# Start-up of the shared attention stage: order of the first loads, queue of the first bias load, and PE warm-up during the first tile

A Trainium2 kernel in raw Bass, reviewed for correctness before it was run.

## The reference

~~~python
import jax, jax.numpy as jnp
from jax import lax
import numpy as np
D_MODEL = 1024
BATCH = 1
SEQ = 2048
DEPTH = 1
DN_HEADS = 4
DN_HEAD_DIM = 128
DN_WIDTH = DN_HEADS * DN_HEAD_DIM
DN_CONV = 5
DN_CHUNK = 64
N_DIR = 2
SWA_Q_HEADS = 8
SWA_KV_HEADS = 2
SWA_HEAD_DIM = 64
SWA_WIDTH = SWA_Q_HEADS * SWA_HEAD_DIM
SWA_KV_WIDTH = SWA_KV_HEADS * SWA_HEAD_DIM
WINDOW = 128
BLOCK = 128
ROPE_THETA = 10000.0
EPS = 1e-6
MIX_WIDTH = DN_WIDTH + SWA_WIDTH
SPLITS = (DN_WIDTH, DN_WIDTH, DN_WIDTH, DN_WIDTH, N_DIR * DN_HEADS, N_DIR * DN_HEADS,
          SWA_WIDTH, SWA_KV_WIDTH, SWA_KV_WIDTH, SWA_WIDTH)
IN_WIDTH = 4 * DN_WIDTH + 2 * N_DIR * DN_HEADS + 2 * SWA_WIDTH + 2 * SWA_KV_WIDTH
def rms_norm(x, w):
    xf = x.astype(jnp.float32)
    y = xf * lax.rsqrt(jnp.mean(xf * xf, axis=-1, keepdims=True) + EPS)
    return (y * w.astype(jnp.float32)).astype(x.dtype)
def l2_norm(x):
    return x * lax.rsqrt(jnp.sum(x * x, axis=-1, keepdims=True) + EPS)
def rope_tables(seq, dim):
    inv_freq = ROPE_THETA ** (-jnp.arange(0, dim, 2, dtype=jnp.float32) / dim)
    ang = jnp.arange(seq, dtype=jnp.float32)[:, None] * inv_freq[None, :]
    ang = jnp.concatenate([ang, ang], axis=-1)
    return jnp.cos(ang), jnp.sin(ang)
def rotary(x, cos, sin):
    half = x.shape[-1] // 2
    rot = jnp.concatenate([-x[..., half:], x[..., :half]], axis=-1)
    return x * cos[:, None, :] + rot * sin[:, None, :]
def centred_depthwise_conv(x, w):
    pad = (w.shape[0] - 1) // 2
    return lax.conv_general_dilated(
        x, w[:, None, :].astype(x.dtype), window_strides=(1,), padding=[(pad, pad)],
        dimension_numbers=('NWC', 'WIO', 'NWC'), feature_group_count=x.shape[-1])
def gated_delta_rule_chunked(q, k, v, g, beta):
    b, t, h, dk = q.shape
    dv = v.shape[-1]
    c = DN_CHUNK
    n = t // c
    def to_chunks(a):
        return jnp.moveaxis(a.reshape(b, n, c, h, *a.shape[3:]), 3, 1)
    q, k, v, g, beta = (to_chunks(a) for a in (q, k, v, g, beta))
    g = jnp.cumsum(g, axis=-1)
    incl = jnp.tril(jnp.ones((c, c), dtype=bool))
    strict = jnp.tril(jnp.ones((c, c), dtype=bool), -1)
    decay = jnp.exp(jnp.where(incl, g[..., :, None] - g[..., None, :], -jnp.inf))
    k_beta = k * beta[..., None]
    m = jnp.where(strict, jnp.einsum('bhncd,bhnsd->bhncs', k_beta, k) * decay, 0.0)
    eye = jnp.eye(c, dtype=q.dtype)
    t_inv = lax.linalg.triangular_solve(eye + m, jnp.broadcast_to(eye, m.shape),
                                        left_side=True, lower=True, unit_diagonal=True)
    u = jnp.einsum('bhncs,bhnse->bhnce', t_inv, v * beta[..., None])
    w = jnp.einsum('bhncs,bhnsd->bhncd', t_inv, k_beta * jnp.exp(g)[..., None])
    a_intra = jnp.where(incl, jnp.einsum('bhncd,bhnsd->bhncs', q, k) * decay, 0.0)
    def step(state, inp):
        q_i, k_i, u_i, w_i, g_i, a_i = inp
        v_new = u_i - jnp.einsum('bhcd,bhde->bhce', w_i, state)
        o = (jnp.einsum('bhcd,bhde->bhce', q_i * jnp.exp(g_i)[..., None], state)
             + jnp.einsum('bhcs,bhse->bhce', a_i, v_new))
        g_last = g_i[..., -1]
        k_dec = k_i * jnp.exp(g_last[..., None] - g_i)[..., None]
        state = state * jnp.exp(g_last)[..., None, None] + jnp.einsum('bhcd,bhce->bhde', k_dec, v_new)
        return state, o
    xs = tuple(jnp.moveaxis(a, 2, 0) for a in (q, k, u, w, g, a_intra))
    state0 = jnp.zeros((b, h, dk, dv), dtype=q.dtype)
    _, o = lax.scan(step, state0, xs)
    o = jnp.moveaxis(o, 0, 2)
    return jnp.moveaxis(o, 1, 3).reshape(b, t, h, dv)
def gated_deltanet_bidir(q, k, v, beta_logit, decay_logit, conv_w, a_log, dt_bias):
    b, s, _ = q.shape
    qkv = jax.nn.silu(centred_depthwise_conv(jnp.concatenate([q, k, v], axis=-1), conv_w))
    q, k, v = jnp.split(qkv.astype(jnp.float32), 3, axis=-1)
    q = l2_norm(q.reshape(b, s, DN_HEADS, DN_HEAD_DIM)) * (DN_HEAD_DIM ** -0.5)
    k = l2_norm(k.reshape(b, s, DN_HEADS, DN_HEAD_DIM))
    v = v.reshape(b, s, DN_HEADS, DN_HEAD_DIM)
    beta = jax.nn.sigmoid(beta_logit.astype(jnp.float32).reshape(b, s, N_DIR, DN_HEADS))
    dl = decay_logit.astype(jnp.float32).reshape(b, s, N_DIR, DN_HEADS)
    g = -jnp.exp(a_log.astype(jnp.float32)) * jax.nn.softplus(dl + dt_bias.astype(jnp.float32))
    fwd = gated_delta_rule_chunked(q, k, v, g[:, :, 0], beta[:, :, 0])
    flip = lambda a: jnp.flip(a, axis=1)
    bwd = flip(gated_delta_rule_chunked(flip(q), flip(k), flip(v), flip(g[:, :, 1]), flip(beta[:, :, 1])))
    return fwd + bwd
def windowed_gqa_with_sinks(q, k, v, q_norm_w, k_norm_w, sinks):
    b, s, _ = q.shape
    nb = s // BLOCK
    nw = WINDOW // BLOCK
    span = BLOCK + 2 * WINDOW
    grp = SWA_Q_HEADS // SWA_KV_HEADS
    cos, sin = rope_tables(s, SWA_HEAD_DIM)
    q = rotary(rms_norm(q.astype(jnp.float32).reshape(b, s, SWA_Q_HEADS, SWA_HEAD_DIM), q_norm_w), cos, sin)
    k = rotary(rms_norm(k.astype(jnp.float32).reshape(b, s, SWA_KV_HEADS, SWA_HEAD_DIM), k_norm_w), cos, sin)
    v = v.astype(jnp.float32).reshape(b, s, SWA_KV_HEADS, SWA_HEAD_DIM)
    qb = q.reshape(b, nb, BLOCK, SWA_KV_HEADS, grp, SWA_HEAD_DIM)
    def band(a):
        ap = jnp.pad(a, ((0, 0), (WINDOW, WINDOW), (0, 0), (0, 0)))
        ab = ap.reshape(b, nb + 2 * nw, BLOCK, SWA_KV_HEADS, SWA_HEAD_DIM)
        return jnp.concatenate([ab[:, i:i + nb] for i in range(2 * nw + 1)], axis=2)
    kb, vb = band(k), band(v)
    scores = jnp.einsum('bnqhgd,bnkhd->bnhgqk', qb, kb) * (SWA_HEAD_DIM ** -0.5)
    q_pos = jnp.arange(nb)[:, None] * BLOCK + jnp.arange(BLOCK)[None, :]
    k_pos = jnp.arange(nb)[:, None] * BLOCK - WINDOW + jnp.arange(span)[None, :]
    rel = k_pos[:, None, :] - q_pos[:, :, None]
    valid = (jnp.abs(rel) <= WINDOW) & (k_pos[:, None, :] >= 0) & (k_pos[:, None, :] < s)
    scores = jnp.where(valid[None, :, None, None], scores, -jnp.inf)
    sink = sinks.astype(jnp.float32).reshape(SWA_KV_HEADS, grp)[None, None, :, :, None, None]
    mx = jnp.maximum(jnp.max(scores, axis=-1, keepdims=True), sink)
    p = jnp.exp(scores - mx)
    denom = jnp.sum(p, axis=-1, keepdims=True) + jnp.exp(sink - mx)
    out = jnp.einsum('bnhgqk,bnkhd->bnqhgd', p / denom, vb)
    return out.reshape(b, s, SWA_WIDTH)
def first_inputs(seed: int = 0) -> dict:
    key = jax.random.key(seed)
    ks = jax.random.split(key, 12)
    x = jax.random.normal(ks[0], (BATCH, SEQ, D_MODEL), jnp.float32)
    norm_w = 1.0 + 0.02 * jax.random.normal(ks[1], (DEPTH, D_MODEL), jnp.float32)
    w_in = jax.random.normal(ks[2], (DEPTH, D_MODEL, IN_WIDTH), jnp.float32) * D_MODEL ** -0.5
    dn_conv_w = jax.random.normal(ks[3], (DEPTH, DN_CONV, 3 * DN_WIDTH), jnp.float32) * DN_CONV ** -0.5
    dn_a_log = jnp.log(jax.random.uniform(ks[4], (DEPTH, N_DIR, DN_HEADS), jnp.float32, 1.0, 16.0))
    dt = jnp.exp(jax.random.uniform(ks[5], (DEPTH, N_DIR, DN_HEADS), jnp.float32,
                                    float(np.log(1e-3)), float(np.log(1e-1))))
    dn_dt_bias = dt + jnp.log(-jnp.expm1(-dt))
    dn_out_norm_w = 1.0 + 0.02 * jax.random.normal(ks[6], (DEPTH, DN_HEAD_DIM), jnp.float32)
    swa_q_norm_w = 1.0 + 0.02 * jax.random.normal(ks[7], (DEPTH, SWA_HEAD_DIM), jnp.float32)
    swa_k_norm_w = 1.0 + 0.02 * jax.random.normal(ks[8], (DEPTH, SWA_HEAD_DIM), jnp.float32)
    swa_sinks = jax.random.normal(ks[9], (DEPTH, SWA_Q_HEADS), jnp.float32)
    w_out = jax.random.normal(ks[10], (DEPTH, MIX_WIDTH, D_MODEL), jnp.float32) * MIX_WIDTH ** -0.5
    return {'x': x, 'norm_w': norm_w, 'w_in': w_in, 'dn_conv_w': dn_conv_w, 'dn_a_log': dn_a_log,
            'dn_dt_bias': dn_dt_bias, 'dn_out_norm_w': dn_out_norm_w, 'swa_q_norm_w': swa_q_norm_w,
            'swa_k_norm_w': swa_k_norm_w, 'swa_sinks': swa_sinks, 'w_out': w_out}
def first_block(x, norm_w, w_in, dn_conv_w, dn_a_log, dn_dt_bias, dn_out_norm_w,
              swa_q_norm_w, swa_k_norm_w, swa_sinks, w_out):
    b, s, _ = x.shape
    cuts = []
    acc = 0
    for width in SPLITS[:-1]:
        acc += width
        cuts.append(acc)
    for l in range(DEPTH):
        h = rms_norm(x, norm_w[l])
        proj = h @ w_in[l].astype(h.dtype)
        (dn_q, dn_k, dn_v, dn_z, dn_beta, dn_decay,
         sw_q, sw_k, sw_v, sw_z) = jnp.split(proj, cuts, axis=-1)
        dn = gated_deltanet_bidir(dn_q, dn_k, dn_v, dn_beta, dn_decay,
                                  dn_conv_w[l], dn_a_log[l], dn_dt_bias[l])
        dn = rms_norm(dn, dn_out_norm_w[l]).reshape(b, s, DN_WIDTH)
        dn = dn * jax.nn.silu(dn_z.astype(jnp.float32))
        sw = windowed_gqa_with_sinks(sw_q, sw_k, sw_v, swa_q_norm_w[l], swa_k_norm_w[l], swa_sinks[l])
        sw = sw * jax.nn.silu(sw_z.astype(jnp.float32))
        mix = jnp.concatenate([dn, sw], axis=-1).astype(x.dtype)
        x = x + mix @ w_out[l].astype(x.dtype)
    return x
CHUNK = 64
N_LEFT_CHUNKS = 8
BAND = (N_LEFT_CHUNKS + 1) * CHUNK
ATT_HEADS = 8
ATT_HEAD_DIM = 64
D_ATT = ATT_HEADS * ATT_HEAD_DIM
D_CONV = D_MODEL // 2
CONV_WIDTH = 3
MAX_REL = 128
N_REL = 2 * MAX_REL + 1
NEG_BIG = -1e30
IN_SIZES = (D_ATT, D_ATT, D_ATT, D_ATT, D_CONV, D_CONV, D_CONV, D_CONV, D_MODEL, D_MODEL)
IN_COLS = sum(IN_SIZES)
IN_SPLITS = tuple(int(s) for s in np.cumsum(IN_SIZES)[:-1])
def rmsnorm(x, g):
    xf = x.astype(jnp.float32)
    r = lax.rsqrt(jnp.mean(xf * xf, axis=-1, keepdims=True) + EPS)
    return (xf * r).astype(x.dtype) * g
def chunked_rel_attention(q, k, v, rel_bias):
    b, s, h, dh = q.shape
    nc = s // CHUNK
    qc = q.reshape(b, nc, CHUNK, h, dh)
    kc = k.reshape(b, nc, CHUNK, h, dh)
    vc = v.reshape(b, nc, CHUNK, h, dh)
    pad = ((0, 0), (N_LEFT_CHUNKS, 0), (0, 0), (0, 0), (0, 0))
    kp = jnp.pad(kc, pad)
    vp = jnp.pad(vc, pad)
    kb = jnp.concatenate([kp[:, j:j + nc] for j in range(N_LEFT_CHUNKS + 1)], axis=2)
    vb = jnp.concatenate([vp[:, j:j + nc] for j in range(N_LEFT_CHUNKS + 1)], axis=2)
    scale = ATT_HEAD_DIM ** -0.5
    scores = jnp.einsum('bcqhd,bckhd->bhcqk', qc, kb).astype(jnp.float32) * scale
    rel = np.arange(CHUNK)[:, None] + N_LEFT_CHUNKS * CHUNK - np.arange(BAND)[None, :]
    idx = np.clip(rel, -MAX_REL, MAX_REL) + MAX_REL
    bias = rel_bias[:, idx].astype(jnp.float32)
    kpos = np.arange(nc)[:, None] * CHUNK - N_LEFT_CHUNKS * CHUNK + np.arange(BAND)[None, :]
    valid = jnp.asarray(kpos >= 0)
    scores = jnp.where(valid[None, None, :, None, :], scores + bias[None, :, None], NEG_BIG)
    p = jax.nn.softmax(scores, axis=-1).astype(v.dtype)
    out = jnp.einsum('bhcqk,bckhd->bcqhd', p, vb)
    return out.reshape(b, s, h * dh)
def causal_depthwise_conv(u, w, bias):
    s = u.shape[1]
    up = jnp.pad(u, ((0, 0), (CONV_WIDTH - 1, 0), (0, 0)))
    return sum(w[t] * up[:, t:t + s] for t in range(CONV_WIDTH)) + bias
def second_inputs(seed: int = 0) -> dict:
    key = jax.random.key(seed)
    ks = jax.random.split(key, 12)
    f32 = jnp.float32
    x = jax.random.normal(ks[0], (BATCH, SEQ, D_MODEL), f32)
    norm_g = 1.0 + 0.05 * jax.random.normal(ks[1], (DEPTH, D_MODEL), f32)
    w_in = jax.random.normal(ks[2], (DEPTH, D_MODEL, IN_COLS), f32) * D_MODEL ** -0.5
    rel_bias = 0.2 * jax.random.normal(ks[3], (DEPTH, ATT_HEADS, N_REL), f32)
    w_att_out = jax.random.normal(ks[4], (DEPTH, D_ATT, D_MODEL), f32) * D_ATT ** -0.5
    conv_w = jax.random.normal(ks[5], (DEPTH, CONV_WIDTH, D_CONV), f32) * CONV_WIDTH ** -0.5
    conv_b = 0.02 * jax.random.normal(ks[6], (DEPTH, D_CONV), f32)
    w_conv_out = jax.random.normal(ks[7], (DEPTH, D_CONV, D_MODEL), f32) * D_CONV ** -0.5
    w_out = jax.random.normal(ks[8], (DEPTH, D_MODEL, D_MODEL), f32) * D_MODEL ** -0.5
    final_norm_g = 1.0 + 0.05 * jax.random.normal(ks[9], (D_MODEL,), f32)
    return {"x": x, "norm_g": norm_g, "w_in": w_in, "rel_bias": rel_bias,
            "w_att_out": w_att_out, "conv_w": conv_w, "conv_b": conv_b,
            "w_conv_out": w_conv_out, "w_out": w_out, "final_norm_g": final_norm_g}
def second_block(x, norm_g, w_in, rel_bias, w_att_out, conv_w, conv_b, w_conv_out, w_out, final_norm_g):
    b, s, _ = x.shape
    for l in range(DEPTH):
        h = rmsnorm(x, norm_g[l])
        proj = jnp.einsum('bsd,de->bse', h, w_in[l])
        q, k, v, z_att, gb, gc, u, z_conv, g_att, g_conv = jnp.split(proj, IN_SPLITS, axis=-1)
        att = chunked_rel_attention(q.reshape(b, s, ATT_HEADS, ATT_HEAD_DIM),
                                    k.reshape(b, s, ATT_HEADS, ATT_HEAD_DIM),
                                    v.reshape(b, s, ATT_HEADS, ATT_HEAD_DIM),
                                    rel_bias[l])
        y_att = jnp.einsum('bsc,cd->bsd', att * jax.nn.silu(z_att), w_att_out[l])
        vconv = causal_depthwise_conv(gc * u, conv_w[l], conv_b[l])
        y_conv = jnp.einsum('bsc,cd->bsd', gb * vconv * jax.nn.silu(z_conv), w_conv_out[l])
        m = jax.nn.sigmoid(g_att) * y_att + jax.nn.sigmoid(g_conv) * y_conv
        x = x + jnp.einsum('bsd,de->bse', m, w_out[l])
    return rmsnorm(x, final_norm_g)
def setup_inputs(seed=0):
    out = dict(first_inputs(seed))
    for name, value in second_inputs(seed + 1).items():
        if name != "x":
            out[name + "_2"] = value
    return out
def reference(
    x, norm_w, w_in, dn_conv_w, dn_a_log, dn_dt_bias, dn_out_norm_w, swa_q_norm_w, swa_k_norm_w,
    swa_sinks, w_out, norm_g_2, w_in_2, rel_bias_2, w_att_out_2, conv_w_2, conv_b_2,
    w_conv_out_2, w_out_2, final_norm_g_2,
):
    x = first_block(
        x, norm_w, w_in, dn_conv_w, dn_a_log, dn_dt_bias, dn_out_norm_w, swa_q_norm_w,
        swa_k_norm_w, swa_sinks, w_out,
    )
    return second_block(
        x, norm_g_2, w_in_2, rel_bias_2, w_att_out_2, conv_w_2, conv_b_2, w_conv_out_2, w_out_2,
        final_norm_g_2,
    )
_drawn_inputs = setup_inputs
def setup_inputs(seed=0):
    import zlib
    import numpy as np
    out = dict(_drawn_inputs(seed))
    spreads = {}
    factors = {'norm_w': 3.812,
     'dn_out_norm_w': 19.309,
     'swa_q_norm_w': 8.0,
     'swa_k_norm_w': 8.0,
     'swa_sinks': 8.0,
     'rel_bias_2': 64.0,
     'conv_b_2': 64.0,
     'norm_g_2': 8.0,
     'w_att_out_2': 5.694}
    for name, (base, spread) in spreads.items():
        noise = np.random.default_rng([zlib.crc32(name.encode()), seed]).standard_normal(out[name].shape)
        drawn = base * np.exp(spread * noise) if base else spread * noise
        out[name] = __import__('jax').numpy.asarray(drawn.astype(out[name].dtype))
    for name, factor in factors.items():
        out[name] = (out[name] * factor).astype(out[name].dtype)
    return out
~~~

## The kernel before

This version passed the check below.

Parts that the change does not touch are left out, as marked.

~~~python
from contextlib import ExitStack
import numpy as np
import concourse.bass as bass
from concourse import mybir
F32 = mybir.dt.float32
F32R = mybir.dt.float32r
BF16 = mybir.dt.bfloat16
I32 = mybir.dt.int32
ALU = mybir.AluOpType
ACT = mybir.ActivationFunctionType
AX_X = mybir.AxisListType.X
P = 128
SEQ = 2048
TILES = SEQ // P
DM = 1024
KT = DM // P
EPS = 1e-6
NCOL = 512
GROUPS = SEQ // NCOL
DN_HEADS = 4
DN_W = DN_HEADS * P
DN_TAPS = 5
DN_TILES = 3 * DN_W // P
GATES = 8
ROW_COLS = 784
ROW_GROUP = ROW_COLS // 2
BETA_AT = 0
SWQ_AT = 16
SWV_AT = SWQ_AT + 640
SW_HEADS = 8
HD = 64
C_ID, C_TRIF, C_TRIB, C_ONES, C_MINF, C_MINB, C_MAXF, C_MAXB = range(8)
C_BAND = 8
N_CONST = 11
LEVELS = (1, 2, 4, 8, 16, 32, 64)
HUGE = 3e38
START = 1
USED = []
class Ctx:
# ... lines 40 to 51 left out
            self.nc.clear_and_free_semaphores(self.last)
            self.last.clear()
        return self.stack.enter_context(self.nc.Block())
    def sb(self, name, shape, dt=F32):
        return self.stack.enter_context(self.nc.sbuf_tensor(f"{self.name}_{name}", shape, dt))
    def ps(self, name, shape):
        return self.stack.enter_context(self.nc.psum_tensor(f"{self.name}_{name}", shape, F32))
    def sem(self, name):
        self.used.append(self.nc.alloc_semaphore(f"{self.name}_{name}"))
        engines = (self.nc.gpsimd, self.nc.scalar, self.nc.vector, self.nc.tensor, self.nc.gpsimd)
        engines[len(self.used) % len(engines)].sem_inc(self.used[-1], START)
        return self.used[-1]
    def sems(self, name, n):
        return [self.sem(f"{name}{i}") for i in range(n)]
def split_products(nc, out, parts, first=True, last=True):
    n = len(parts)
    for i, (ah, al, bh, bl) in enumerate(parts):
        nc.tensor.matmul(out, ah, bh, start=(first and i == 0), stop=False)
        nc.tensor.matmul(out, ah, bl, start=False, stop=False)
        mm = nc.tensor.matmul(out, al, bh, start=False, stop=(last and i == n - 1))
    return mm
def keep_warm(nc, out, warm, n):
    for _ in range(n):
        nc.tensor.matmul(out, warm[:, 0:P], warm[:], start=True, stop=True)
def of_pair(j, t):
    return 2 * j + t, t % 2, j + t // 2
def tile_pairs(eng, step, peel=1):
    H = TILES // 2
    with eng.Fori(0, H - peel) as j:
        for t in range(2):
            step(j, t, 2 * peel + 1 - t)
    for j in range(H - peel, H):
        for t in range(2):
            step(j, t, TILES - 1 - (2 * j + t))
def weight_tiles(c):
    raw = [c.sb(f"wraw{s}", [P, KT, P]) for s in range(2)]
    whi = [c.sb(f"whi{s}", [P, KT, P], F32R) for s in range(2)]
    wlo = [c.sb(f"wlo{s}", [P, KT, P], F32R) for s in range(2)]
    return raw, whi, wlo
def feature_tile(nc, out, whi, wlo, hi, lo):
    for g in range(GROUPS):
        at = slice(g * NCOL, (g + 1) * NCOL)
        mm = split_products(nc, out[:, at], [(whi[:, k, :], wlo[:, k, :], hi[:, k, at], lo[:, k, at])
                                             for k in range(KT)])
    return mm
def norm_project(nc, x, norm_row, consts, w_tiles, conv_w, hi, lo, out, warm):
    PAD = DN_TAPS // 2
    LAST = DN_TILES - 1
    PAIRS = TILES // 2
    with Ctx(nc, "np", USED) as c:
        S = range(2)
# ... lines 103 to 239 left out
        def _(dve):
# ... lines 241 to 283 left out
            for n in range(LAST):
# ... lines 285 to 287 left out
                if n < 2:
                    dve.wait_ge(early_copied[s], GROUPS + START)
                else:
                    dve.wait_ge(copied[s], n // 2 + START)
                dve.wait_ge(stored[s], 16 * (n // 2) + START)
# ... lines 293 to 299 left out
        def _(pe):
            def turn(p):
                for e, t, s, at in rows_of(p):
                    pe.wait_ge(xs_ready[s], t // 4 + 1 + START)
                    pe.wait_ge(h_lo[e], p + START)
                    for k in range(KT):
                        part = slice(k * P, (k + 1) * P)
                        mm = nc.tensor.transpose(pt[e][:, part], xb[s][:, part], ident[:])
                    mm.then_inc(turned[e], 1)
            def early(n, g):
# ... lines 310 to 341 left out
def rows_prepare(nc, w_groups, hi, lo, rows, consts, qkv, pack, warm, next_raw, next_w):
    WR = ROW_GROUP
    NG = 2
    UNITS = NG * TILES
    HALVES = 2 * TILES
    C2 = 2 * P
    with Ctx(nc, "rp", USED) as c:
        S = range(2)
# ... lines 350 to 460 left out
        def _(pe):
# ... lines 462 to 472 left out
            def turn_fm(v):
# ... lines 474 to 480 left out
                mm.then_inc(fm_turned, 1)
            def unit(u, part):
                s = u % 2
                g, t = divmod(u, TILES)
# ... lines 485 to 604 left out
GA, GB = 2, 4
G_CUM, G_NBETA = range(GA)
G_BETA, G_EREST, G_NBETAE, G_ETOT = range(GB)
def gate_rows_decays(nc, raw, hi, lo, out, consts, rows, dt_bias, a_log, gates, warm, next_w, next_split):
    WIDTH = 512
    N = TILES * GATES
    with Ctx(nc, "pg", USED) as c:
# ... lines 612 to 664 left out
        def _(sp):
# ... lines 666 to 672 left out
            sp.dma_start(tri[:, 2, :], consts[:, C_ONES * P:(C_ONES + 1) * P]).then_inc(loaded, 16)
            sp.dma_start(bias[:], dt_bias.to_broadcast([P, GATES])).then_inc(loaded, 16)
            sp.dma_start(alog[:], a_log.to_broadcast([P, GATES])).then_inc(loaded, 16)
            for a in range(4):
# ... lines 677 to 767 left out
        def _(pe):
            keep_warm(nc, pp[0][:], warm, 4)
            for t in range(TILES):
                s = t % 2
                at = slice(t * P, (t + 1) * P)
                if t == 4:
# ... lines 774 to 777 left out
                    nc.tensor.matmul(sums[:, 1, 0:N], tri[:, 2, :], g[:].rearrange("p t g -> p (t g)"), start=True,
                                     stop=True).then_inc(summed, 1)
                pe.wait_ge(copied[s], t // 2 + START)
                for a, ks in enumerate(pieces):
# ... lines 782 to 786 left out
def delta_scan(nc, consts, z_masks, t1_masks, pack, gates, o, warm):
    W = DN_W
    NL = len(LEVELS) - 2
    HP = P // 2
    QP = P // 4
    D = range(2)
    B = range(2)
    at_half = [slice(g * HP, (g + 1) * HP) for g in B]
    cols = [slice(h * P, (h + 1) * P) for h in range(4)]
    with Ctx(nc, "ds", USED) as c:
# ... lines 797 to 861 left out
        N_CONST_DMA = 4
# ... lines 863 to 876 left out
        def packed(ap, b):
            return ap.rearrange("p (h a b) -> p h a b", h=4, b=b)
        def part(d, name):
            return ("k", "v", "k_fm", "q_fm").index(name) + d if name != "kq" else 4 * (1 - d)
        def steps(step):
# ... lines 882 to 1209 left out
        def _(pe):
# ... lines 1211 to 1365 left out
            last_y(0, 0)
            keep_warm(nc, spare[0], warm, 6)
            last_x(0)
            keep_warm(nc, spare[1], warm, 4)
            steps(step)
def gates_rope(nc, raw, first_split, hi, lo, gate_out, consts, rows, norm_row, cos, sin, out, warm):
    NH = 10
    W = NH * HD
    HH = HD // 2
    KINDS = ((0, 8), (8, 10))
    UNITS = 4 * GROUPS
    PAIRS = TILES // 2
    with Ctx(nc, "gr", USED) as c:
        S = range(2)
# ... lines 1380 to 1419 left out
        N_CONST = 48
# ... lines 1421 to 1617 left out
        def _(pe):
# ... lines 1619 to 1627 left out
            def turn(t):
# ... lines 1629 to 1633 left out
                mm.then_inc(turned[s], 1)
            keep_warm(nc, pp[0][:], warm, 4)
            for p in range(PAIRS):
                unit(2 * p)
# ... lines 1638 to 1644 left out
def attention(nc, name, warm, n_warm, consts, load_tile, n_kt, bias_of, bias_shape, load_bias, sink_rows, lanes, shapes, span, out,
              later=None, gate_fm=None, merge=None):
    key_tile, value_at = lanes
    nq, nk_tiles, vw = shapes
    first, end, ahead = span
    scale = float(HD) ** -0.5
    S = range(2)
    G = range(2)
    PAIRS = 4
    with Ctx(nc, name, USED) as c:
        ident = c.sb("ident", [P, P])
        bias = c.sb("bias", bias_shape)
        sink = c.sb("sink", [P, 2, 8])
        qr = c.sb("qr", [P, nq, SEQ])
        kr = c.sb("kr", [P, nk_tiles, SEQ])
        vr = c.sb("vr", [P, TILES, vw])
        neg = [c.sb(f"neg{g}", [P, n_kt * P]) for g in G]
        pr = [[c.sb(f"pr{r}{g}", [P, n_kt * P]) for g in G] for r in S]
        prt = [[c.sb(f"prt{r}{g}", [P, n_kt * P]) for g in G] for r in S]
        nmx = [c.sb(f"nmx{s}", [P, 8]) for s in S]
        den = [c.sb(f"den{s}", [P, 4, 8]) for s in S]
        rden = [c.sb(f"rden{half}", [P, 2, P]) for half in S]
        rd = [c.sb(f"rd{half}", [P, 2, P]) for half in S]
        ob = [c.sb(f"ob{s}", [P, PAIRS, P]) for s in S]
        gb = [c.sb(f"gb{s}", [P, PAIRS, P]) for s in S] if gate_fm is not None else None
        bank = 512 if n_kt * P <= 512 else 1024
        s_ps = [c.ps(f"s{g}", [P, bank]) for g in G]
        t_ps = c.ps("t", [P, 1024])
        o_ps = [c.ps(f"o{half}", [P, 4, P]) for half in S]
        const_in = c.sem("const_in")
        tile_in = c.sem("tile_in")
        scaled = c.sem("scaled")
        scored = c.sems("scored", 2)
# ... lines 1678 to 1698 left out
        stored = c.sems("stored", 2)
        bias_in = c.sems("bias_in", PAIRS)
        if later:
            raw_in = c.sem("raw_in")
            row_const_in = c.sem("row_const_in")
# ... lines 1704 to 1711 left out
        block = c.open_block()
        sinks = sink_rows is not None
        n_const = 1 + 2 * sinks
        bias_parts = 1 if sinks else PAIRS
        LD = load_tile.n_dma
        def wait(eng, sem, count):
            if count > 0:
                eng.wait_ge(sem, count + START)
        def span_of(t):
            lo = max(0, t + ahead + 1 - n_kt)
            n = min(TILES, t + ahead + 1) - lo
            return t, t // 2, t % 2, lo, n, (n_kt - (t + ahead + 1 - lo)) * P
        def program(tile, flush):
            for t in range(TILES):
                tile(span_of(t - 1) if t else None, span_of(t))
            flush(span_of(TILES - 1))
        def lagged(before, now, m, lag):
            return (now, m - lag) if m >= lag else (before, m - lag + PAIRS)
        @block.sync
        def _(sp):
            load_tile(sp, 0, qr, kr, vr, tile_in)
            sp.dma_start(ident[:], consts[:, C_ID * P:(C_ID + 1) * P]).then_inc(const_in, 16)
            for part in range(bias_parts):
                load_bias(sp, bias, part).then_inc(bias_in[part], 16)
            if sinks:
                for a in range(2):
                    sp.dma_start(sink[:, a, :], sink_rows.to_broadcast([P, 8])).then_inc(const_in, 16)
            if later:
                w_out, delta_o, gate_rows, norm_row, ident_src = later.sources
                for s in S:
                    for d in range(2):
                        sp.dma_start(later.of[s][:, d, :], delta_o[d, s]).then_inc(delta_in[s], 16)
            with sp.Fori(1, TILES) as t:
                sp.wait_ge(tile_in, t * (LD * 16) + START)
                load_tile(sp, t, qr, kr, vr, tile_in)
            if merge:
                sp.dma_start(merge.raw[:, 0:4, :], merge.w_att[0]).then_inc(merge_w_in, 16)
                sp.dma_start(merge.raw[:, 4:8, :], merge.w_conv[0]).then_inc(merge_w_in, 16)
                sp.dma_start(merge.clo[:].bitcast(F32), merge.yconv.rearrange("m p t -> p m t")).then_inc(merge_in, 16)
                sp.wait_ge(merge_w_in, 32 + START)
                sp.wait_ge(merge_in, 16 + START)
            if later:
                sp.dma_start(later.raw[:], w_out).then_inc(raw_in, 16)
                sp.dma_start(later.wrow[:], norm_row.to_broadcast([P, P])).then_inc(row_const_in, 16)
                sp.dma_start(later.ident[:], ident_src[:, C_ID * P:(C_ID + 1) * P]).then_inc(row_const_in, 16)
                for s in S:
                    sp.dma_start(later.gate[s][:], gate_rows[s]).then_inc(row_const_in, 16)
                sp.wait_ge(raw_in, 16 + START)
                sp.wait_ge(row_const_in, 64 + START)
            for s in S:
                sp.wait_ge(stored[s], 16 * TILES // 2 + START)
        if later:
            @block.gpsimd
            def _(pool):
                for s in S:
                    pool.wait_ge(delta_in[s], 32 + START)
                    of = later.of[s]
                    nc.gpsimd.tensor_tensor(of[:, 0, :], of[:, 0, :], of[:, 1, :], ALU.add).then_inc(both_summed[s], 1)
                    pool.wait_ge(both_summed[s], 1 + START)
                    nc.gpsimd.tensor_tensor(of[:, 1, :], of[:, 0, :], of[:, 0, :], ALU.mult).then_inc(both_squared[s], 1)
        @block.tensor
        def _(pe):
            keep_warm(nc, t_ps[:, 0:NCOL], warm, n_warm)
            pe.wait_ge(const_in, 16 * n_const + START)
            def scores(now, m):
                t, u, s, lo, n, b0 = now
                M = PAIRS * t + m
                if m == 0:
                    pe.wait_ge(tile_in, LD * 16 * min(TILES, t + ahead + 1) + START)
                for g in G:
                    wait(pe, max_done[g], M)
                for a in range(0, n * P, 512):
                    w = min(512, n * P - a)
                    for g in G:
                        rows = slice(HD * g, HD * g + HD)
                        mm = nc.tensor.matmul(s_ps[g][:, a:a + w], qr[rows, m, t * P:(t + 1) * P],
                                              kr[rows, key_tile(m), lo * P + a:lo * P + a + w], start=True, stop=True)
                        if a + w == n * P:
                            mm.then_inc(scored[g], 1)
            def turn(now, m, g):
                t, u, s, lo, n, b0 = now
                M = PAIRS * t + m
                pe.wait_ge(exp_done[g], M + 1 + START)
                wait(pe, pt_copied[1 - g], M + g)
                for a in range(n):
                    mm = nc.tensor.transpose(t_ps[:, a * P:(a + 1) * P], pr[m % 2][g][:, a * P:(a + 1) * P], ident[:])
                mm.then_inc(turned[g], 1)
            def values(now, m):
                t, u, s, lo, n, b0 = now
                M = PAIRS * t + m
# ... lines 1802 to 1806 left out
                for a in range(n):
                    for g in G:
                        v0 = value_at(m, g)
                        mm = nc.tensor.matmul(o_ps[half][HD * g:HD * g + HD, m % 2, :], vr[:, lo + a, v0:v0 + HD],
                                              prt[m % 2][g][:, a * P:(a + 1) * P], start=(a == 0), stop=(a == n - 1))
                        if a == n - 1:
                            mm.then_inc(weighed[g], 1)
            def spread(now, half):
                t, u, s, lo, n, b0 = now
                pe.wait_ge(den_inv[half], t + 1 + START)
                for r in range(2):
                    mm = nc.tensor.transpose(o_ps[half][:, 2 + r, :], rden[half][:, r, :], ident[:])
                mm.then_inc(spread_done[half], 1)
            def behind(before, now, m):
                t1, m1 = lagged(before, now, m, 1)
                t2, m2 = lagged(before, now, m, 2)
                if t1:
                    turn(t1, m1, 0)
                if t2:
                    values(t2, m2)
                if t1:
                    turn(t1, m1, 1)
                if t2 and m2 % 2:
                    spread(t2, m2 // 2)
            def tile(before, now):
                for m in range(PAIRS):
                    scores(now, m)
                    behind(before, now, m)
            def flush(last):
                behind(last, None, 0)
                values(last, PAIRS - 1)
                spread(last, 1)
            program(tile, flush)
        @block.vector
        def _(dve):
            def denominators(now, half):
                t, u, s, lo, n, b0 = now
                at = slice(4 * half, 4 * half + 4)
                for g in G:
                    dve.wait_ge(exp_done[g], PAIRS * t + 2 * half + 2 + START)
                if sinks:
                    dve.wait_ge(sink_exp[half], t + 1 + START)
                    nc.vector.tensor_tensor(den[s][:, 0, at], den[s][:, 0, at], den[s][:, 2, at], ALU.add).then_inc(
                        den_sum[half], 1)
                    dve.wait_ge(den_sum[half], t + 1 + START)
                nc.vector.reciprocal(den[s][:, 3, at], den[s][:, 0, at]).then_inc(inverted[half], 1)
                dve.wait_ge(inverted[half], t + 1 + START)
                wait(dve, spread_done[half], t)
                nc.vector.tensor_copy(rden[half][:].rearrange("p r (g d) -> p (r g) d", g=2),
                                      den[s][:, 3, at].unsqueeze(2).to_broadcast([P, 4, HD])).then_inc(den_inv[half], 1)
            def finish(now, half):
# ... lines 1858 to 1861 left out
                nc.vector.tensor_tensor(ob[s][:, 2 * half:2 * half + 2, :], o_ps[half][:, 0:2, :], rd[half][:],
                                        ALU.mult).then_inc(half_done[half], 1)
                if gb is not None:
                    pair = slice(2 * half, 2 * half + 2)
                    dve.wait_ge(gate_in[s], 16 * u + 16 + START)
                    dve.wait_ge(half_done[half], t + 1 + START)
                    ins = nc.vector.tensor_tensor(ob[s][:, pair, :], ob[s][:, pair, :], gb[s][:, pair, :], ALU.mult)
                    ins.then_inc(normed[s] if half else half_gated, 1)
                elif half:
                    dve.wait_ge(half_done[half], t + 1 + START)
# ... lines 1872 to 1879 left out
            def tile(before, now):
                t, u, s, lo, n, b0 = now
                for m in range(PAIRS):
                    if before is None and not sinks:
                        dve.wait_ge(bias_in[m], 16 + START)
                        pair = slice(2 * m, 2 * m + 2)
                        nc.vector.tensor_scalar(bias[:, pair, :], bias[:, pair, :], 1.0 / scale, None, ALU.mult).then_inc(
                            scaled, 1)
                        dve.wait_ge(scaled, m + 1 + START)
                    for g in G:
                        h = 2 * m + g
                        M = PAIRS * t + m
                        dve.wait_ge(scored[g], M + 1 + START)
                        wait(dve, exp_done[g], M)
                        nc.vector.tensor_tensor_reduce(neg[g][:, 0:n * P], s_ps[g][:, 0:n * P],
                                                       bias_of(bias, h)[:, b0:b0 + n * P], -scale,
                                                       sink[:, 1, h:h + 1] if sinks else HUGE, ALU.add, ALU.min,
                                                       nmx[s][:, h:h + 1]).then_inc(max_done[g], 1)
                        if h == 1 and before:
                            finish(before, 0)
                            denominators(before, 1)
                        if h == 3 and sinks:
                            sink_minus_max(now, 0)
                        if h == 5:
                            denominators(now, 0)
                        if merge and t == 13 and h == 2:
                            dve.wait_ge(merge_hi, 1 + START)
                            nc.vector.tensor_tensor(merge.wlo[:], merge.raw[:], merge.whi[:].bitcast(F32),
                                                    ALU.subtract).then_inc(merge_lo, 1)
                        if h == 7 and before:
                            finish(before, 1)
                        if h == 7 and sinks:
                            sink_minus_max(now, 1)
                        if later and t in (2, 3) and h == 4:
                            head_squares(t - 2)
                        if later and t >= 8 and h in (2, 6):
                            round_off(2 * (t - 8) + h // 4)
            def head_squares(s):
                dve.wait_ge(both_squared[s], 1 + START)
                nc.vector.reduce_sum(later.st[s][:, 0, :], later.of[s][:, 1, :].rearrange("p (h d) -> p h d", h=4),
                                     AX_X).then_inc(head_summed[s], 1)
                dve.wait_ge(head_summed[s], 1 + START)
                nc.vector.tensor_scalar(later.st[s][:, 1, :], later.st[s][:, 0, :], 1.0 / P, EPS, ALU.mult,
                                        ALU.add).then_inc(head_eps[s], 1)
            def round_off(i):
                dve.wait_ge(raw_hi, i + 1 + START)
                nc.vector.tensor_tensor(later.piece(later.wlo, i), later.piece(later.raw, i),
                                        later.piece(later.whi, i).bitcast(F32), ALU.subtract).then_inc(raw_lo, 1)
            def flush(last):
                finish(last, 0)
                denominators(last, 1)
                finish(last, 1)
            if sinks:
                dve.wait_ge(const_in, 16 * n_const + START)
                nc.vector.tensor_scalar(sink[:, 1, :], sink[:, 1, :], -1.0, None, ALU.mult).then_inc(scaled, 1)
                dve.wait_ge(scaled, 1 + START)
                dve.wait_ge(bias_in[0], 16 + START)
            program(tile, flush)
        @block.scalar
        def _(act):
            act.wait_ge(const_in, 16 * n_const + START)
            def exponent(now, m, g):
                t, u, s, lo, n, b0 = now
                M = PAIRS * t + m
                h = 2 * m + g
                act.wait_ge(max_done[g], M + 1 + START)
                wait(act, turned[g], M - 1)
                if h == 0:
                    wait(act, normed[s], u)
                nc.scalar.activation(pr[m % 2][g][:, 0:n * P], neg[g][:, 0:n * P], ACT.Exp, bias=nmx[s][:, h:h + 1],
                                     scale=-1.0, accum_out=den[s][:, 0, h:h + 1]).then_inc(exp_done[g], 1)
            def copy_turned(now, m, g):
                t, u, s, lo, n, b0 = now
                M = PAIRS * t + m
                act.wait_ge(turned[g], M + 1 + START)
                wait(act, weighed[g], M - 1)
                nc.scalar.copy(prt[m % 2][g][:, 0:n * P], t_ps[:, 0:n * P]).then_inc(pt_copied[g], 1)
            def sink_exponent(now, half):
                t, u, s, lo, n, b0 = now
                at = slice(4 * half, 4 * half + 4)
                act.wait_ge(sink_diff[half], t + 1 + START)
                nc.scalar.activation(den[s][:, 2, at], den[s][:, 1, at], ACT.Exp).then_inc(sink_exp[half], 1)
# ... lines 1962 to 1965 left out
            def store(now):
                t, u, s, lo, n, b0 = now
                act.wait_ge(normed[s], u + 1 + START)
                act.dma_start(out[:, :, t * P:(t + 1) * P].rearrange("m p t -> p m t"), ob[s][:]).then_inc(
                    stored[s], 16)
            def tile(before, now):
                for m in range(PAIRS):
                    which, mm = lagged(before, now, m, 1)
                    if m == 0 and before:
                        copy_spread(before, 0)
                    if m == 2 and before:
                        copy_spread(before, 1)
                    for g in G:
                        if which:
                            copy_turned(which, mm, g)
                        exponent(now, m, g)
                        if m == 0 and g == 0 and gb is not None:
                            t, u, s = now[0:3]
                            act.dma_start(gb[s][:], gate_fm[:, :, t * P:(t + 1) * P].rearrange("m p t -> p m t")).then_inc(
                                gate_in[s], 16)
                        if m == 0 and g == 0 and sinks and before:
                            sink_exponent(before, 1)
                        if merge and now[0] == 12 and m == 2 and g == 1:
                            act.wait_ge(merge_w_in, 32 + START)
                            nc.scalar.copy(merge.whi[:], merge.raw[:]).then_inc(merge_hi, 1)
                        if m == 2 and g == 0 and sinks:
                            sink_exponent(now, 0)
                    if m == 3 and before:
                        store(before)
                    if later and 7 <= now[0] < 15 and m in (1, 3):
                        round_raw(2 * (now[0] - 7) + m // 2)
            def round_raw(i):
                act.wait_ge(raw_in, 16 + START)
                nc.scalar.copy(later.piece(later.whi, i), later.piece(later.raw, i)).then_inc(raw_hi, 1)
            def flush(last):
                copy_spread(last, 0)
# ... lines 2002 to 2006 left out
                store(last)
                if later:
                    for s in S:
                        act.wait_ge(head_eps[s], 1 + START)
                        nc.scalar.activation(later.st[s][:, 2, :], later.st[s][:, 1, :], ACT.Sqrt).then_inc(head_root, 1)
            program(tile, flush)
class MixAhead:
    def __init__(self, nc, stack, w_out, delta_o, gate_rows, norm_row, consts):
        def sb(name, shape, dt=F32):
            return stack.enter_context(nc.sbuf_tensor(f"ahead_{name}", shape, dt))
# ... lines 2017 to 2025 left out
    PIECES = 16
# ... lines 2027 to 2029 left out
def mix_output(nc, delta_o, sw_fm, gate_rows, gate_fm, ahead, x, out, warm):
    W = DN_W
    with Ctx(nc, "mo", USED) as c:
        S = range(2)
# ... lines 2034 to 2048 left out
        H = TILES // 2
# ... lines 2050 to 2080 left out
        def _(pool):
            for s in S:
                pool.wait_ge(m["rows_in"][s], 32 + START)
                nc.gpsimd.tensor_tensor(sw[s][:], sw[s][:], gsw[s][:], ALU.mult).then_inc(m["sw_gated"][s], 1)
            with pool.Fori(1, H) as j:
                for s in S:
                    pool.wait_ge(m["rows_in"][s], 80 * j + 32 + START)
# ... lines 2088 to 2175 left out
        def _(pe):
# ... lines 2177 to 2183 left out
            def step(j, t, follow):
# ... lines 2185 to 2193 left out
                mm.then_inc(m["product"][s], 1)
            keep_warm(nc, pp[0][:, 0:NCOL], warm, 8)
            turn(0, 0)
            keep_warm(nc, pp[0][:, 0:NCOL], warm, 4)
            pe.wait_ge(first_lo, 1 + START)
            for ks in (range(0, 4), range(4, 8)):
# ... lines 2200 to 2207 left out
            step(0, 1, 2)
            with pe.Fori(1, H - 1) as j:
                for t in range(2):
                    step(j, t, 3 - t)
            for t in range(2):
                step(H - 1, t, 1 - t)
N_COMB = 7
A11, A12, A22, S1, S3, S2, S4 = range(N_COMB)
HALF = SEQ // 2
K4W = KT // 2
def norm_combine(nc, name, x, norm_row, consts, chi, clo, later, w_first, w_raw, w_split, warm):
    PAIRS = TILES // 2
    with Ctx(nc, name, USED) as c:
        S = range(2)
# ... lines 2222 to 2254 left out
        TOP, LOW, MID = slice(A11, A12 + 1), slice(A22, S3 + 1), slice(S2, S4 + 1)
        STORED, KEPT = range(2)
# ... lines 2257 to 2261 left out
        def _(sp):
            def load(n):
                for e in S if n < PAIRS else ():
                    s = 2 * (n % 2) + e
                    if n >= 2:
# ... lines 2267 to 2273 left out
            for n in range(0, PAIRS, 2):
# ... lines 2275 to 2277 left out
                sp.wait_ge(s4_ready[STORED], n // 2 + 1 + START)
                sp.dma_start(later[:, :, place(n)], cb[STORED][:]).then_inc(stored, 16)
                load(n + 4)
                if n == PAIRS - 4:
                    for r in S:
                        for q in S:
                            sp.dma_start(w_raw[r][q], w_first[q][:, r * K4W:(r + 1) * K4W, :]).then_inc(
                                w_ahead if r or q else w0_in, 16)
            sp.wait_ge(stored, 16 * PAIRS // 2 + START)
            sp.wait_ge(w_ahead, 48 + START)
# ... lines 2288 to 2393 left out
STEPS = 7
A_OF = (A11, S2, S3, S1, A12, S4, A22)
B11, T2, T3, T1, B21, B22, T4 = range(STEPS)
C22, C11, C12, C21 = range(4)
BANKS = 6
# ... lines 2399 to 2401 left out
def project_second(nc, w_tiles, conv_w, consts, chi, clo, later, raw, w_split, qk, v_rows, z, yconv, sig, warm):
    KINDS = second_units()
    NU = len(KINDS)
    UNITS = [(R, j, KINDS[j]) for R in range(2) for j in range(NU)]
    N = len(UNITS)
    PAD = 2
    PLAIN = {"qk": (qk, 0), "z": (z, 6), "sig": (sig, 16)}
    ROWS_OF = (1, 0, 0, 1)
    COLS_OF = (1, 0, 1, 0)
# ... lines 2411 to 2418 left out
    with Ctx(nc, "pj", USED) as c:
        S = range(2)
# ... lines 2421 to 2435 left out
        VT = [c.ps(f"vt{s}", [P, 4, P]) for s in S]
# ... lines 2437 to 2471 left out
        def block_free(eng, b, u):
# ... lines 2473 to 2475 left out
            elif before == "v":
                eng.wait_ge(v_turned[b % 2], 2 * count(("v",), u) - (1 if b < 2 else 0) + START)
            elif before == "gate":
                eng.wait_ge(gated, count(("gate",), u) + START)
# ... lines 2480 to 2482 left out
        def _(sp):
# ... lines 2484 to 2498 left out
            def load_a(n):
                i, h = divmod(n, 2)
                if n >= 3:
                    sp.wait_ge(a_lo[(n - 3) % 2], (n - 3) // 2 + 1 + START)
                sp.dma_start(a_raw[n % 3][:], later[:, A_OF[i], 2 * h:2 * h + 2]).then_inc(a_in[n % 3], 16)
            def store(b, u):
                R, j, what = UNITS[u]
# ... lines 2506 to 2575 left out
        def _(act):
# ... lines 2577 to 2596 left out
            def shape(b, u):
                what = kind(u)
                if what in ("z", "sig") or (what == "mix" and b in (C12, C22)):
                    act.wait_ge(added[b], u + 1 + START)
                    nc.scalar.activation(out_block(b), out_block(b), ACT.Sigmoid if what == "sig" else ACT.Silu).then_inc(
                        shaped[b], 1)
            def copy_v(b, u):
# ... lines 2604 to 2643 left out
        def _(dve):
# ... lines 2645 to 2664 left out
            def convolve(u):
# ... lines 2666 to 2676 left out
                dve.wait_ge(gated, n + 1 + START)
                dve.wait_ge(edge, 1 + n + 1 + (i + 1 if R == 1 else 0) + START)
                if R == 0:
                    nc.vector.tensor_copy(carry[:, i, :], gu[:, HALF:HALF + PAD])
# ... lines 2681 to 2817 left out
class MergeAhead:
    def __init__(self, nc, stack, yconv, w_att, w_conv):
        def sb(name, shape, dt):
            return stack.enter_context(nc.sbuf_tensor(f"merge_{name}", shape, dt))
# ... lines 2822 to 2826 left out
def merge_branches(nc, att_fm, ahead, sig, out, warm):
    K4 = 4
    with Ctx(nc, "mb", USED) as c:
        S = range(2)
        G = range(GROUPS)
# ... lines 2832 to 2962 left out
def final_output(nc, m_fm, w_out, x, norm_row, out, warm):
    with Ctx(nc, "fo", USED) as c:
        S = range(2)
# ... lines 2966 to 2984 left out
        H = TILES // 2
# ... lines 2986 to 3095 left out
def build(nc, d, out, scratch, stack, stage=lambda name: True):
# ... lines 3097 to 3105 left out
    warm = stack.enter_context(nc.sbuf_tensor("warm", [P, NCOL], BF16))
    if stage("dense1"):
        with nc.sbuf_tensor("h_hi", [P, KT, SEQ], F32R) as hi, nc.sbuf_tensor("h_lo", [P, KT, SEQ], F32R) as lo:
            norm_project(nc, d["x"], d["norm_w"], d["consts"], d["w_fm1"], d["conv1"], hi, lo, proj_fm, warm)
            with nc.sbuf_tensor("gate_raw", [P, KT, 512], F32) as gate_raw:
                rows_prepare(nc, d["w_rows1"], hi, lo, proj_rows, d["consts"], proj_fm, pack, warm, gate_raw[:],
                             d["w_gate1"][0])
                with nc.sbuf_tensor("gate_hi", [P, KT, P], F32R) as gate_hi, \
                        nc.sbuf_tensor("gate_lo", [P, KT, P], F32R) as gate_lo:
# ... lines 3115 to 3135 left out
    if stage("dense2"):
        with nc.sbuf_tensor("h2_hi", [P, N_COMB, 4, K4W, P], F32R) as chi, \
                nc.sbuf_tensor("h2_lo", [P, N_COMB, 4, K4W, P], F32R) as clo, \
                nc.sbuf_tensor("w2_raw", [P, 2, 2, K4W, P], F32) as w_raw, \
                nc.sbuf_tensor("w2_hi", [P, K4W, P], F32R) as w_hi, nc.sbuf_tensor("w2_lo", [P, K4W, P], F32R) as w_lo:
# ... lines 3141 to 3156 left out
def chunk_attention(nc, d, qk_fm, v_rows, z_fm, out, merge, warm):
    def load_tile(sp, t, qr, kr, vr, sem):
        at = bass.ds(t * P, P)
        sp.dma_start(qr[:, :, at], qk_fm[0:4, :, at].rearrange("m p t -> p m t")).then_inc(sem, 16)
        sp.dma_start(kr[:, :, at], qk_fm[4:8, :, at].rearrange("m p t -> p m t")).then_inc(sem, 16)
        sp.dma_start(vr[:, bass.ds(t, 1), :], v_rows[t].unsqueeze(1)).then_inc(sem, 16)
    load_tile.n_dma = 3
    attention(nc, "ca", warm, 8, d["consts"], load_tile, 5, lambda bias, h: bias[:, h, :], [P, 8, 5 * P],
              lambda sp, bias, m: sp.dma_start(bias[:, 2 * m:2 * m + 2, :], d["rel_bias"][:, 2 * m:2 * m + 2, :]), None,
              (lambda m: m, lambda m, g: HD * (2 * m + g)), (4, 4, 512), (5, TILES - 1, 0), out,
              gate_fm=z_fm, merge=merge)
def window_attention(nc, d, rope_fm, rows, out, later, warm):
    def load_tile(sp, t, qr, kr, vr, sem):
        at = bass.ds(t * P, P)
        sp.dma_start(qr[:, :, at], rope_fm[t, :, 0:4, :]).then_inc(sem, 16)
        sp.dma_start(kr[:, :, at], rope_fm[t, :, 4:5, :]).then_inc(sem, 16)
        sp.dma_start(vr[:, bass.ds(t, 1), :], rows[t, :, SWV_AT:SWV_AT + P].unsqueeze(1)).then_inc(sem, 16)
    load_tile.n_dma = 3
    attention(nc, "wa", warm, 16, d["consts"], load_tile, 3, lambda bias, h: bias, [P, 3 * P],
# ... lines 3176 to 3178 left out
def host_layout(inputs):
# ... lines 3180 to 3190 left out
    def level_mask(b, flip):
        c = np.arange(64)
        R, C = (r[:, None] % 64) // b, c[None, :] // b
# ... lines 3194 to 3205 left out
    def tiles_of(m):
        return groups(m, P)
    def groups(m, width):
        k = m.shape[0] // P
        return np.ascontiguousarray(m.reshape(k, P, m.shape[1] // width, width).transpose(2, 1, 0, 3))
    return {
# ... lines 3212 to 3217 left out
        "rope_norm": np.concatenate([np.tile(a["swa_q_norm_w"][0], 8), np.tile(a["swa_k_norm_w"][0], 2)]).reshape(1, 640),
# ... lines 3219 to 3243 left out
def kernel(**inputs):
# ... lines 3245 to 3248 left out
    d = {n: nc.dram_tensor(f"in_{n}", a.shape, mybir.dt.from_np(a.dtype), kind="ExternalInput").ap()
         for n, a in arrays.items()}
    out = nc.dram_tensor("out", [TILES, P, DM], F32, kind="ExternalOutput").ap()
    def scratch(name, shape):
        return nc.dram_tensor(f"scratch_{name}", shape, F32, kind="Internal").ap()
# ... lines 3254 to 3258 left out
~~~

## The change

The change shortens the start of both attention stages. The second sequence tile is requested right behind the first instead of after a round trip, and the first bias part moves to the scalar queue so that it does not stand behind the tile loads. The window stage also fetches tiles 2 and 3 before the delta rows. While the first tile has little work, the tensor engine runs dummy matmuls into an unused part of `t_ps` to keep its clock up.

~~~diff
--- before.py
+++ after.py
@@ -69,11 +69,11 @@
         nc.tensor.matmul(out, ah, bh, start=(first and i == 0), stop=False)
         nc.tensor.matmul(out, ah, bl, start=False, stop=False)
         mm = nc.tensor.matmul(out, al, bh, start=False, stop=(last and i == n - 1))
     return mm
-def keep_warm(nc, out, warm, n):
+def keep_warm(nc, out, warm, n, width=NCOL):
     for _ in range(n):
-        nc.tensor.matmul(out, warm[:, 0:P], warm[:], start=True, stop=True)
+        nc.tensor.matmul(out, warm[:, 0:P], warm[:, 0:width], start=True, stop=True)
 def of_pair(j, t):
     return 2 * j + t, t % 2, j + t // 2
 def tile_pairs(eng, step, peel=1):
     H = TILES // 2
@@ -1730,19 +1730,23 @@
         @block.sync
         def _(sp):
             load_tile(sp, 0, qr, kr, vr, tile_in)
             sp.dma_start(ident[:], consts[:, C_ID * P:(C_ID + 1) * P]).then_inc(const_in, 16)
-            for part in range(bias_parts):
+            load_tile(sp, 1, qr, kr, vr, tile_in)
+            for part in range(1, bias_parts):
                 load_bias(sp, bias, part).then_inc(bias_in[part], 16)
             if sinks:
                 for a in range(2):
                     sp.dma_start(sink[:, a, :], sink_rows.to_broadcast([P, 8])).then_inc(const_in, 16)
             if later:
                 w_out, delta_o, gate_rows, norm_row, ident_src = later.sources
+                for t in range(2, 4):
+                    sp.wait_ge(tile_in, t * (LD * 16) + START)
+                    load_tile(sp, t, qr, kr, vr, tile_in)
                 for s in S:
                     for d in range(2):
                         sp.dma_start(later.of[s][:, d, :], delta_o[d, s]).then_inc(delta_in[s], 16)
-            with sp.Fori(1, TILES) as t:
+            with sp.Fori(4 if later else 2, TILES) as t:
                 sp.wait_ge(tile_in, t * (LD * 16) + START)
                 load_tile(sp, t, qr, kr, vr, tile_in)
             if merge:
                 sp.dma_start(merge.raw[:, 0:4, :], merge.w_att[0]).then_inc(merge_w_in, 16)
@@ -1772,8 +1776,9 @@
         @block.tensor
         def _(pe):
             keep_warm(nc, t_ps[:, 0:NCOL], warm, n_warm)
             pe.wait_ge(const_in, 16 * n_const + START)
+            beside = t_ps[:, max(n_kt * P, NCOL):max(n_kt * P, NCOL) + 3 * P]
             def scores(now, m):
                 t, u, s, lo, n, b0 = now
                 M = PAIRS * t + m
                 if m == 0:
@@ -1830,8 +1835,10 @@
                     spread(t2, m2 // 2)
             def tile(before, now):
                 for m in range(PAIRS):
                     scores(now, m)
+                    if not before:
+                        keep_warm(nc, beside, warm, 3 if m else 10, 3 * P)
                     behind(before, now, m)
             def flush(last):
                 behind(last, None, 0)
                 values(last, PAIRS - 1)
@@ -1936,8 +1943,9 @@
                 dve.wait_ge(bias_in[0], 16 + START)
             program(tile, flush)
         @block.scalar
         def _(act):
+            load_bias(act, bias, 0).then_inc(bias_in[0], 16)
             act.wait_ge(const_in, 16 * n_const + START)
             def exponent(now, m, g):
                 t, u, s, lo, n, b0 = now
                 M = PAIRS * t + m
~~~

## The check

The check is the build for the chip, then a run in the instruction-level simulator with its race detector on. The run must end, and the outputs must be finite and agree with the reference within bounds. The ways it can end:

A. it passes
B. a data race: two accesses to the same memory (SBUF, PSUM or DRAM) that nothing orders, a PSUM bank conflict among them
C. a semaphore race: a wait that different increments can meet, or an increment or clear that is not ordered with a wait and can change what the wait sees
D. deadlock or hang: instructions wait on each other for ever, whether the build finds the cycle, the simulator stops, or the run times out
E. NaN or inf turns up in an output or on the way
F. wrong values: finite, but they differ from the reference by more than the check allows
G. a read of memory that was never written or still holds another tile's data, or an access out of bounds
H. the build refuses the kernel: no space, an operand or instruction that the hardware rules do not allow, or a check of the builder such as low-precision accumulation
I. the chip stops the program with an error

## The review, before the run

**`tile_in` (least trust).** Each `load_tile` issues three DMAs that add 16 each, so one tile adds LD*16 = 48 on top of START = 1.

Before the change, load t was issued only after `sp.wait_ge(tile_in, t * (LD * 16) + START)`. At most one tile was therefore in flight, and every threshold 48k+1 meant exactly that tiles 0..k-1 had landed. Now `load_tile(sp, 1, ...)` follows load 0 with only the `ident` DMA between them and no wait. Six DMAs share the semaphore.

The reader is PE: `pe.wait_ge(tile_in, LD * 16 * min(TILES, t + ahead + 1) + START)`.

- Window stage: it spans three key tiles, centred, so `ahead` should be 1 (that line is not shown). The first wait is then 48*2+1 = 97, the full total of loads 0 and 1. Loads 2 and 3 wait for 97 and 145, and the loop from 4 waits for 193 onward. This is sound.
- Chunk stage: the span is `(5, TILES - 1, 0)`, so `ahead` = 0. The first wait is 48*1+1 = 49, while up to 96 increments are outstanding. By the count alone, tile 1's `qr`, `kr` or `vr` DMA can supply part of the 48 while a DMA of tile 0 is unfinished.

After that wait PE reads `qr[rows, m, 0:128]` and `kr[..., 0:128]`, and later `vr[:, 0]`. `const_in` (n_const = 1) counts only `ident`. Sharing the SP queue does not make 49 unambiguous: the Trainium skill's page "DMA: Bandwidth & Descriptors" says completion is not FIFO per issuing engine, and that two in-flight DMAs on one semaphore can satisfy the earlier one's wait early. The rest of the kernel keeps to this rule: `bias_in` has one semaphore per part, and `raw_in` and `row_const_in` are separate. A checker that asks which increments can meet a wait should refuse 49 here.

**SP loop in the chunk stage.** `later` is None, so `Fori(2, TILES)` first waits for 97. Tiles 2..15 are loaded once each, and later PE waits (97, 145, ...) are full totals again. Only t = 0 is ambiguous.

**`bias_in[0]`.** It has one DMA, now from ACT, and `range(1, bias_parts)` skips part 0 on SP, so it gets 16 exactly once. DVE waits 16+START in both variants. The chunk lambda uses its engine argument; the window lambda is hidden but takes the same call. ACT issues it before its `const_in` wait, so no cycle appears.

**Warm-up target.** For n_kt = 5, `beside` is columns 640:1024 of `t_ps`; for n_kt = 3 it is 512:896. Each is 384 fp32 inside the second 2 KiB bank. It runs only when `before` is None, at t = 0. There `turn` writes and `copy_turned` reads `t_ps[:, 0:n*P]` with n = 1 (chunk) or 2 (window), all in the first bank. No bank is shared with ACT or DVE, and no accumulation group is open there. When chunk tiles later reach columns 512:640, PE order and fresh transposes cover it.

**PSUM space.** Nothing is added. The chunk stage uses 4+2+2 = 8 banks as before.

**`keep_warm` width.** The default NCOL leaves the other calls unchanged. `warm` is [P, 512] bf16, so 384 columns are in range.

**`delta_in`.** It is issued later than before, but still 2×16 per semaphore against waits of 32. The pool engine's own waits on `delta_in` are unchanged. No deadlock found.

**Numerics.** No arithmetic changes. In the simulator the DMAs may well complete in order with correct values, so the ordering check is the more likely detector.

A 0.12, B 0.05, C 0.78, D 0.01, E 0.005, F 0.01, G 0.01, H 0.01, I 0.005.

Forecast: C.

## The result

The version failed with a semaphore race.

~~~text
SemaphoreRace: PE (I-30250) waits for semaphore $163 ca_tile_in >= 49, which can be met by DVE (I-30130) (incremented it to 17), SP (I-30185) (incremented it to 33), SP (I-30186) (incremented it to 49) and also by SP (I-30188) (incremented it to 65), SP (I-30189) (incremented it to 81), SP (I-30190) (incremented it to 97): on hardware the wait may pass after either.
~~~

## The repair

A later version passed the same check. Against the failing version:

~~~diff
--- before.py
+++ after.py
@@ -1725,20 +1725,23 @@
             for t in range(TILES):
                 tile(span_of(t - 1) if t else None, span_of(t))
             flush(span_of(TILES - 1))
         def lagged(before, now, m, lag):
             return (now, m - lag) if m >= lag else (before, m - lag + PAIRS)
         @block.sync
         def _(sp):
             load_tile(sp, 0, qr, kr, vr, tile_in)
             sp.dma_start(ident[:], consts[:, C_ID * P:(C_ID + 1) * P]).then_inc(const_in, 16)
+            for part in range(1, min(2, bias_parts)):
+                load_bias(sp, bias, part).then_inc(bias_in[part], 16)
+            sp.wait_ge(tile_in, LD * 16 + START)
             load_tile(sp, 1, qr, kr, vr, tile_in)
-            for part in range(1, bias_parts):
+            for part in range(2, bias_parts):
                 load_bias(sp, bias, part).then_inc(bias_in[part], 16)
             if sinks:
                 for a in range(2):
                     sp.dma_start(sink[:, a, :], sink_rows.to_broadcast([P, 8])).then_inc(const_in, 16)
             if later:
                 w_out, delta_o, gate_rows, norm_row, ident_src = later.sources
                 for t in range(2, 4):
                     sp.wait_ge(tile_in, t * (LD * 16) + START)
                     load_tile(sp, t, qr, kr, vr, tile_in)
~~~

## Why

**The fault.** Three `dma_start` calls in `load_tile` each add 16 to `tile_in`, so one tile is worth LD*16 = 48 on top of START = 1. The change made SP issue `load_tile(sp, 0, ...)`, then the `ident` DMA (which counts on `const_in`), then `load_tile(sp, 1, qr, kr, vr, tile_in)`, with no wait in between. Six increments of 16 on one semaphore may then be in flight together.

The reader is PE, in `scores` when `m == 0`: `pe.wait_ge(tile_in, LD * 16 * min(TILES, t + ahead + 1) + START)`. The chunk stage passes the span `(5, TILES - 1, 0)`, so `ahead` is 0. Trip t = 0 therefore waits for 48*1 + 1 = 49, and no other t gives 49. That is the wait in the message, on `ca_tile_in`.

The value 49 does not say which DMAs have finished. Three increments from any mix of the six, plus START, reach it. The message lists increments up to 49 and then "also by" SP I-30188, I-30189 and I-30190, at 65, 81 and 97. Counted in code order, these are the second tile: load 0 has three DMAs ending with I-30186, the unlisted I-30187 fits the `ident` DMA, and the next three are load 1.

Before the change, load 1 stood in the loop `with sp.Fori(1, TILES) as t:` behind `sp.wait_ge(tile_in, t * (LD * 16) + START)`. At most one tile was then in flight, and every threshold meant exactly the tiles it named.

By the same arithmetic the other `tile_in` waits in the chunk stage hold. `Fori(2, TILES)` starts with a wait for 97, the full total of loads 0 and 1, and every later load waits for the full total before it.

**The repair.** The line that removes the fault is `sp.wait_ge(tile_in, LD * 16 + START)` in front of `load_tile(sp, 1, ...)`. SP now issues load 1 only once `tile_in` has reached 49, and only START and load 0 can have brought it there. When PE's wait for 49 passes, load 0 is complete.

This is a cure and not a way round the checker: it restores a real order between the two tiles. It also takes back the early issue of tile 1, which again costs a round trip.

The loop `for part in range(1, min(2, bias_parts))` puts bias part 1 on SP's queue before SP stops at the new wait, and `range(2, bias_parts)` keeps that part from being loaded twice. These lines only place a load; each part has its own semaphore in `bias_in`, so they do not touch the fault. The dummy matmuls into `beside`, the bias load on ACT and the window stage's early loads of tiles 2 and 3 stay as they were, and the later version passed with them.

**What is not settled.** The message credits the step to 17 to DVE I-30130 and does not list the first DMA of load 0. That would fit a START increment made on the vector engine and counted after that DMA, but the `Ctx.sem` call order is not fully shown. The message also does not show whether any simulated value came out wrong. It names no window-stage semaphore. With `ahead` = 1 the first wait there would be 97, a full total, but the line that sets that span is left out. A separate semaphore for each in-flight tile would keep the early issue and remove the ambiguity; not run.

## On a chip

Taken alone, the wait for 49 could do harm, since PE may pass it while part of tile 0 of `qr` or `kr` has not landed; here PE has first waited for the full count of `ident`, which SP issues behind load 0 on the same queue and over the same 16 engines, so tile 0 has likely landed before PE forms scores. This rests on the Trainium skill's page "DMA: Bandwidth & Descriptors", which reports that two in-flight DMAs sharing a semaphore let the earlier one's wait pass too soon, seen on trn2 as stale partitions, and that each engine's increment lands only after that engine's earlier writes; this kernel was not run on a chip here.

## The review in hindsight

The review was right, and the deciding step was working the PE threshold out for each stage on its own. The same line gives 97 where `ahead` is 1, which is a full total of two loads, but 49 in the chunk stage, where `ahead` is 0 and 96 can be outstanding. It also looked at `const_in`, which "counts only `ident`".

It also named the right witness, t = 0 of the chunk stage with a wait of 49, and it judged the ordering check the more likely detector than a wrong value. The tool's message matches that wait and the second tile's three DMAs.

## What to carry to other kernels

When a load is moved ahead of the wait that used to hold it back, recount every wait on its semaphore against all increments that can now be in flight. A threshold that a later load's increments can help to meet, because nothing holds that load back until the earlier ones have landed, names a number of completions, not which DMAs completed, and sharing one issuing queue does not supply the order. Do the count for every caller of a shared routine, since here one parameter, `ahead`, decided whether the first wait was a full total. Wait for the full count before the next load, as the repair does, or give each in-flight load its own semaphore, or make the reader wait for the full total of the loads in flight.
